# A change to a kernel

A Trainium2 kernel in Tile. Each change is traced through the code before it is run; then its result is given, and at the end why.

## The inputs

From the reference program:

~~~python
D_MODEL = 1024
BATCH = 1
SEQ = 512
DEPTH = 1
DEC_BATCH = 1
DEC_SEQ = 1024
PAST_LEN = 128
D_POOL = D_MODEL // 2
D_RWKV = D_MODEL - D_POOL
POOL_WINDOWS = (2, 4, 8, 16)
N_POOL_GROUPS = len(POOL_WINDOWS)
POOL_GROUP = D_POOL // N_POOL_GROUPS
HEAD_DIM = 64
N_HEADS = D_RWKV // HEAD_DIM
R_DECAY = 64
R_AAA = 64
R_GATE = 160
N_DIR = 2
D_FF = 2816
P_RWKV = 3 * D_RWKV + N_DIR * R_DECAY + N_DIR * R_AAA + R_GATE
P_IN = D_POOL + P_RWKV
N_MOD = 9
RMS_EPS = 1e-6
GN_EPS = 64e-5
L2_EPS = 1e-12
kernel_name = "hybrid_pool_rwkv7_macaron_encoder"
_drawn_inputs = setup_inputs
def setup_inputs(seed: int = 0) -> dict:
    key = jax.random.key(seed)
    ks = iter(jax.random.split(key, 48))
    f32 = jnp.float32
    nrm = lambda shape, scale: scale * jax.random.normal(next(ks), shape, f32)
    L, D, F = DEPTH, D_MODEL, D_FF
    return {
        "x_prompt": nrm((BATCH, SEQ, D), 1.0),
        "x_sample": nrm((DEC_BATCH, DEC_SEQ, D), 1.0),
        "c_prompt": nrm((BATCH, D), 1.0),
        "c_sample": nrm((DEC_BATCH, D), 1.0),
        "ada_w": nrm((L, D, N_MOD * D), 0.5 * D ** -0.5),
        "ada_b": nrm((L, N_MOD * D), 0.01),
        "n1_pre": 1.0 + nrm((L, D), 0.05),
        "n1_post": 1.0 + nrm((L, D), 0.05),
        "f1_w1": nrm((L, D, F), D ** -0.5),
        "f1_w3": nrm((L, D, F), D ** -0.5),
        "f1_w2": nrm((L, F, D), F ** -0.5),
        "nm_pre": 1.0 + nrm((L, D), 0.05),
        "nm_post": 1.0 + nrm((L, D), 0.05),
        "w_in": nrm((L, D, P_IN), D ** -0.5),
        "shift_mu": jax.random.uniform(next(ks), (L, P_RWKV), f32),
        "pool_w": nrm((L, N_POOL_GROUPS, POOL_GROUP, POOL_GROUP), POOL_GROUP ** -0.5),
        "pool_scale": 1.0 + nrm((L, D_POOL), 0.1),
        "w0": -1.0 + nrm((L, N_DIR, D_RWKV), 0.5),
        "w2": nrm((L, N_DIR, R_DECAY, D_RWKV), R_DECAY ** -0.5),
        "a0": nrm((L, N_DIR, D_RWKV), 0.5),
        "a2": nrm((L, N_DIR, R_AAA, D_RWKV), 0.5 * R_AAA ** -0.5),
        "g2": nrm((L, R_GATE, D_RWKV), R_GATE ** -0.5),
        "k_k": 0.85 + nrm((L, D_RWKV), 0.05),
        "k_a": 1.0 + nrm((L, D_RWKV), 0.05),
        "r_k": nrm((L, D_RWKV), 0.5),
        "lnx_g": 1.0 + nrm((L, D_RWKV), 0.05),
        "lnx_b": nrm((L, D_RWKV), 0.01),
        "w_out": nrm((L, D, D), D ** -0.5),
        "n2_pre": 1.0 + nrm((L, D), 0.05),
        "n2_post": 1.0 + nrm((L, D), 0.05),
        "f2_w1": nrm((L, D, F), D ** -0.5),
        "f2_w3": nrm((L, D, F), D ** -0.5),
        "f2_w2": nrm((L, F, D), F ** -0.5),
    }
def setup_inputs(seed=0):
    import zlib
    import numpy as np
    out = dict(_drawn_inputs(seed))
    spreads = {}
    factors = {'ada_b': 4.013,
     'n1_pre': 4.813,
     'n1_post': 6.992,
     'nm_pre': 2.693,
     'nm_post': 3.946,
     'pool_scale': 13.205,
     'w2': 3.737,
     'k_k': 64.0,
     'k_a': 4.307,
     'lnx_g': 64.0,
     'lnx_b': 64.0,
     'n2_pre': 5.64,
     'n2_post': 7.981,
     'w0': 6.266}
    for name, (base, spread) in spreads.items():
        noise = np.random.default_rng([zlib.crc32(name.encode()), seed]).standard_normal(out[name].shape)
        drawn = base * np.exp(spread * noise) if base else spread * noise
        out[name] = __import__('jax').numpy.asarray(drawn.astype(out[name].dtype))
    for name, factor in factors.items():
        out[name] = (out[name] * factor).astype(out[name].dtype)
    return out
~~~

## The kernel

This version passes the check below. Parts that the changes do not touch are left out, as marked.

~~~python
import math
from contextlib import ExitStack
import concourse.bass as bass
import concourse.tile as tile
from concourse import mybir
from concourse.masks import make_identity
from concourse._compat import with_exitstack
F32 = mybir.dt.float32
F32R = mybir.dt.float32r
I32 = mybir.dt.int32
AF = mybir.ActivationFunctionType
ALU = mybir.AluOpType
PSUM = bass.MemoryType.PSUM
DRAM = bass.MemoryType.DRAM
P = 128
D = 1024
KT = D // P
DFF = 2816
NF = DFF // P
TB = 512
L = 64
NC = TB // L
DECAY_C = math.exp(-0.5)
# ... lines 24 to 28 left out
def rev(ap):
    a = [list(x) for x in ap.ap]
    st, n = a[-1]
# ... lines 32 to 34 left out
def encoder_kernel(ctx, tc, x_prompt, x_sample, c_prompt, c_sample, ada_w, ada_b, n1_pre, n1_post,
                   f1_w1, f1_w3, f1_w2, nm_pre, nm_post, w_in, shift_mu, pool_w, pool_scale,
                   w0, w2, a0, a2, g2, k_k, k_a, r_k, lnx_g, lnx_b, w_out,
                   n2_pre, n2_post, f2_w1, f2_w3, f2_w2, y_prompt, y_sample, dbg=None):
    nc = tc.nc
    V, S, G, T = nc.vector, nc.scalar, nc.gpsimd, nc.tensor
# ... lines 41 to 48 left out
    ps = ctx.enter_context(tc.tile_pool(name="pside", bufs=1, space=PSUM))
    dp = ctx.enter_context(tc.tile_pool(name="scratch", bufs=1, space=DRAM))
    def ct(shape, dt=F32, name="c"):
        n = nm(name)
        return cp.tile(shape, dt, name=n, tag=n)
# ... lines 54 to 56 left out
    def mt(shape, tag, bufs, dt=F32, pool=None):
        return (pool or mp).tile(shape, dt, name=nm(tag), tag=tag, bufs=bufs)
    def pt(shape, tag, bufs, pool=None):
        return (pool or pm).tile(shape, F32, name=nm(tag), tag=tag, bufs=bufs)
# ... lines 61 to 65 left out
    def spawn(gen, prio):
        procs.append(Proc(gen, prio))
# ... lines 68 to 91 left out
    def has(*k):
        return lambda: all(x in flags for x in k)
    def mm(out, lhsT, rhs, start=True, stop=True):
        T.matmul(out, lhsT, rhs, start=start, stop=stop, skip_group_check=True)
    def tr(out, in_, ident_):
        T.transpose(out, in_, ident_)
    ident = ct([P, P], name="ident")
    make_identity(nc, ident)
    ones_col = ct([P, 1], name="ones")
    G.memset(ones_col, 1.0)
    bones2 = ct([P, 2], name="bones2")
    G.memset(bones2, 0.0)
    G.memset(bones2[0:64, 0:1], 1.0)
    G.memset(bones2[64:128, 1:2], 1.0)
    bones = ct([P, P], name="bones")
    G.memset(bones, 0.0)
    G.memset(bones[0:64, 0:64], 1.0)
    G.memset(bones[64:128, 64:128], 1.0)
    center = ct([P, P], name="center")
    V.scalar_tensor_tensor(center, bones, -1.0 / 64, ident, ALU.mult, ALU.add)
    mask = ct([P, 2, L], name="mask")
    G.memset(mask, 1.0)
    for half in range(2):
        G.affine_select(out=mask[64 * half:64 * half + 64, 0, :], in_=mask[64 * half:64 * half + 64, 0, :],
                        pattern=[[1, L]], compare_op=ALU.is_gt, fill=0.0, base=0, channel_multiplier=-1)
        G.affine_select(out=mask[64 * half:64 * half + 64, 1, :], in_=mask[64 * half:64 * half + 64, 1, :],
                        pattern=[[1, L]], compare_op=ALU.is_ge, fill=0.0, base=0, channel_multiplier=-1)
    rst = ct([P, TB], name="rst")
    G.memset(rst, 1.0)
    G.memset(rst.rearrange("p (c l) -> p c l", l=L)[:, :, 0:1], 0.0)
    edge = ct([P, 4, 2, PAD], name="edge")
    G.memset(edge, 1.0)
    for gi, w in enumerate(WINDOWS):
        for i in range(w // 2):
# ... lines 126 to 175 stand in the diff
        vec = lambda i: vA[:, 72 + 8 * i:80 + 8 * i].unsqueeze(2).to_broadcast([P, KT, 2])
        lo = modT[:, 16 * g:16 * g + 8, :]
        hi = modT[:, 16 * g + 8:16 * g + 16, :] if g < 4 else None
        pre = lambda o, m, i: V.scalar_tensor_tensor(coef[:, o], m, 1.0, vec(i), ALU.add, ALU.mult)
        post = lambda o, m, i, c: V.scalar_tensor_tensor(coef[:, o], m, c, vec(i), ALU.mult, ALU.mult)
        cpy = lambda o, m: V.tensor_copy(coef[:, o], m)
        if g == 0:
            pre(0, hi, 0)
            cpy(1, lo)
        if g == 1:
            post(2, lo, 1, 0.5)
            cpy(4, hi)
        if g == 2:
            pre(3, lo, 2)
            post(5, hi, 3, 1.0)
        if g == 3:
            cpy(7, lo)
# ... lines 193 to 199 stand in the diff
            if i < len(items):
                g, kt = items[i]
                n = 2048 if g < 4 else 1024
                t = mt([P, 2048], "ada", 3, pool=pool)
                nc.sync.dma_start(t[:, 0:n], ada_w[0, kt * P:(kt + 1) * P, g * 2048:g * 2048 + n])
                tiles[i] = t
        load(0)
        load(1)
        po = mr = None
        for i, (g, kt) in enumerate(items):
            load(i + 2)
            nch = 4 if g < 4 else 2
            if kt == 0:
                po = pt([P, TB], "s0", 1, pool=ps)
            t = tiles.pop(i)
# ... lines 215 to 220 stand in the diff
                    mr = mt([P, TB], "modrow", 1, pool=pool)
                    G.memset(mr, 0.0)
                for j in range(nch):
                    S.activation(mr[32 * j:32 * j + 2, :], po[32 * j:32 * j + 2, :], AF.Copy)
                yield 0, 2500
                pq = pt([P, TB], "s1", 1, pool=ps)
                for i4 in range(4):
                    tr(pq[:, i4 * P:(i4 + 1) * P], mr[:, i4 * P:(i4 + 1) * P], ident)
                msl = slice(16 * g, 16 * g + 4 * nch)
                V.tensor_tensor(modT[:, msl, :].rearrange("p (j i) b -> p j i b", i=4),
                                pq.rearrange("p (i j q) -> p j i q", i=4, j=4)[:, 0:nch, :, 0:2],
                                vA[:, msl].rearrange("p (j i) -> p j i", i=4).unsqueeze(3)
                                .to_broadcast([P, nch, 4, 2]), ALU.add)
                ada_finish(g)
                yield 450, 0
        flags.add(("ada", groups[-1]))
    class WStream:
# ... lines 238 to 240 left out
        def load(self, upto):
            while self.nl <= min(upto, len(self.items) - 1):
                t = mt([P, D], "wraw", 3)
                for d_, s_ in self.items[self.nl](t):
                    nc.sync.dma_start(d_, s_)
                self.raw[self.nl] = t
                self.nl += 1
        def split(self, upto):
            while self.ns <= min(upto, len(self.items) - 1):
                self.load(self.ns)
                t = self.raw.pop(self.ns)
                wh = mt([P, D], "whi", 3, F32R)
                wl = mt([P, D], "wlo", 3, F32R)
                S.activation(wh, t, AF.Copy)
                G.tensor_tensor(wl, t, wh.bitcast(F32), ALU.subtract)
                self.out[self.ns] = (wh, wl)
                self.ns += 1
        def get(self, ahead=2):
# ... lines 259 to 261 left out
            self.load(i + ahead + 3)
# ... lines 263 to 295 left out
    held = set()
# ... lines 297 to 311 left out
    class Sumsq:
        def __init__(self, eng=None):
            self.acc, self.eng = None, eng or V
        def add(self, ap):
            if self.acc is None:
                self.acc = mt([P, TB], "acc", 1)
                S.activation(self.acc, ap, AF.Square)
            else:
                sq = mt([P, TB], "sq", 2)
                S.activation(sq, ap, AF.Square)
                self.eng.tensor_tensor(self.acc, self.acc, sq, ALU.add)
        def finish(self):
            pr = pt([P, TB], "y", 2)
            for j in range(4):
                mm(pr[:, j:j + 1], self.acc[:, j * P:(j + 1) * P], ones_col)
            ms = mt([P, 16], "ms", 2)
            V.tensor_scalar(ms[:, 0:4], pr[:, 0:4], 1.0 / D, RMS_EPS, op0=ALU.mult, op1=ALU.add)
            self.r = rsqrt(ms[:, 0:4], 4, "rstat", 6)
    def bcast(r):
        pb = pt([P, TB], "y", 2)
        for j in range(4):
            tr(pb[:, j * P:(j + 1) * P], r[:, j:j + 1].to_broadcast([P, P]), ident)
        rb = mt([P, TB], "rb", 1)
        S.activation(rb, pb, AF.Copy)
        return rb
    NB = 3
    GROUP = (1, 1, 0)
    xs = [dt_([KT, P, TB], "xs") for _ in range(NB)]
    XIN = (x_sample[0, 0:TB, :], x_sample[0, TB:2 * TB, :], x_prompt[0])
    YOUT = (y_sample[0, 0:TB, :], y_sample[0, TB:2 * TB, :], y_prompt[0])
    stats, hbuf, ybuf = {}, {}, {}
    zq = []
    def xload(src, kt):
        t = mt([P, TB], "xk", 2)
        nc.sync.dma_start(t, src[kt])
        return t
    def xget_of(src):
        nxt = {0: xload(src, 0)}
        def get(kt):
            if kt + 1 < KT:
                nxt[kt + 1] = xload(src, kt + 1)
            return nxt.pop(kt)
        return get
    def h_tiles(key, pool=None):
        hbuf[key] = (mt([P, KT, TB], "hh", 1, F32R, pool), mt([P, KT, TB], "hl", 1, F32R, pool))
        return hbuf[key]
    def prenorm(key, stat, xget, ci, g, pool=None, fast=False):
        yield from take("norm")
        rb = bcast(stat)
        yield 440, 1500
        hh, hl = h_tiles(key, pool)
        if xget is None:
            xget = xget_of(xs[key[1]])
        for kt in range(KT):
            t = mt([P, TB], "sq", 2)
            (V if fast else G).tensor_tensor(t, xget(kt), rb, ALU.mult)
            S.activation(t, t, AF.Identity, bias=coef[:, ci + 1, kt, g:g + 1], scale=coef[:, ci, kt, g:g + 1])
            S.activation(hh[:, kt, :], t, AF.Copy)
            V.tensor_tensor(hl[:, kt, :], t, hh[:, kt, :].bitcast(F32), ALU.subtract)
# ... lines 371 to 398 stand in the diff
        sq.finish()
        stats[("x1", b)] = sq.r
        yield 20, 2000
        flags.add(("x1", b))
    def mm3(out, w, h, sl, first, last):
        (wh, wl), (hh, hl) = w, h
        mm(out, wh[:, sl], hh, start=first, stop=False)
        mm(out, wh[:, sl], hl, start=False, stop=False)
        mm(out, wl[:, sl], hh, start=False, stop=last)
    def dense(out, w, h):
        for kt in range(KT):
            mm3(out, w, (h[0][:, kt, :], h[1][:, kt, :]), slice(kt * P, (kt + 1) * P), kt == 0, kt == KT - 1)
            yield 650, 0
    def post_gen(b, stage, y, sq, ci, last=False):
        g = GROUP[b]
        yield from take("norm")
        sq.finish()
# ... lines 416 to 422 stand in the diff
            V.tensor_tensor(y[:, kt, :], y[:, kt, :], rb, ALU.mult)
            V.scalar_tensor_tensor(y[:, kt, :], y[:, kt, :], coef[:, ci, kt, g:g + 1], xk, ALU.mult, ALU.add)
# ... lines 425 to 443 stand in the diff
        give("acc")
        give("norm")
        flags.add((stage, b))
    def ffn_gen(b, which, key, on_h_free=None, ypool=None):
        yield has(key)
        yield lambda: not zq and "zfin" not in held
        hh, hl = hbuf[key]
        y = None
        gt = {}
        def uv(f):
            pu = pt([P, TB], "u", 1)
            yield from dense(pu, ws.get(), (hh, hl))
            s = mt([P, TB], "s", 1)
            S.activation(s, pu, AF.Silu)
            pv_ = pt([P, TB], "v", 1)
            yield from dense(pv_, ws.get(), (hh, hl))
            V.tensor_tensor(s, s, pv_, ALU.mult)
            gh = mt([P, TB], "gh", 4, F32R)
            gl = mt([P, TB], "gl", 4, F32R)
            S.activation(gh, s, AF.Copy)
            V.tensor_tensor(gl, s, gh.bitcast(F32), ALU.subtract)
            gt[f] = (gh, gl)
        sq = Sumsq()
        def yacc(c):
            nonlocal y
            if c == 0:
                y = mt([P, KT, TB], "y", 1, pool=ypool)
            wa = ws.get()
            wb = ws.get(1)
            for d in range(KT):
                py = pt([P, TB], "y", 2)
                sl = slice(d * P, (d + 1) * P)
                mm3(py, wa, gt[2 * c], sl, True, False)
                mm3(py, wb, gt[2 * c + 1], sl, False, True)
                if c == 0:
                    S.activation(y[:, d, :], py, AF.Copy)
                else:
                    V.tensor_tensor(y[:, d, :], y[:, d, :], py, ALU.add)
                if c == NF // 2 - 1:
                    sq.add(y[:, d, :])
# ... lines 484 to 490 left out
            yield from uv(2 * c + 1)
        if on_h_free:
            on_h_free()
        yield from yacc(NCH - 2)
        yield from take("acc")
        yield from yacc(NCH - 1)
        ybuf[(which, b)] = y
        spawn(post_gen(b, "x%d" % (2 if which == 1 else 4), y, sq, 2 if which == 1 else 8, last=(which == 2)), 1)
    GT = (TB, 2 * TB)
# ... lines 500 to 510 stand in the diff
        return {"zraw": ("zraw", NAHEAD), "zout": ("zout", 3), "zsum": ("zsum", 2), "zsq": ("zsq", 1)}
    def z_finish(g, blocks, kind, j, zt, zw_, gt):
        TT = GT[g]
        NTT = TT // P
        Z = zs[g]
        mid = zt[:, PAD:PAD + TT] if kind != "gw" else None
        if kind == "p":
            w_ = WINDOWS[j]
            cur = zt
# ... lines 520 to 533 left out
            for i, b in enumerate(blocks):
                pz = pt([P, TB], "y", 2)
                mm(pz, gt["w"][:, 2, j * P:(j + 1) * P], zt[:, PAD + i * TB:PAD + (i + 1) * TB])
                o = mt([P, TB], "sq", 2)
                S.activation(o, pz, AF.Copy, scale=pscale[:, j:j + 1])
# ... lines 539 to 541 left out
        if kind == "gw":
            for jj in range(4):
                for i, b in enumerate(blocks):
                    pg = pt([P, TB], "y", 2)
                    sl = slice(jj * P, (jj + 1) * P)
                    ts = slice(i * TB, (i + 1) * TB)
                    mm(pg, gt["w"][:, 0, sl], gt["g"][:, ts], stop=False)
                    mm(pg, gt["w"][96:128, 1, sl], gt["g2"][96:128, ts], start=False)
                    o = mt([P, TB], "sq", 2)
                    S.activation(o, pg, AF.Copy)
                    nc.sync.dma_start(Z["g"][jj][:, ts], o)
# ... lines 553 to 562 left out
        S.activation(out[pr], mid[pr], AF.Copy, scale=mcol1)
# ... lines 564 to 574 left out
        if kind == "k":
            kr = zw_("zsum")[:, 0:TT]
            S.activation(kr, out, AF.Copy, scale=kkv[:, j:j + 1])
            sq = zw_("zsq")
# ... lines 579 to 590 left out
            for i, b in enumerate(blocks):
                pb = pt([P, TB], "y", 2)
                for t4 in range(4):
                    tt = i * 4 + t4
# ... lines 595 to 611 left out
    def z_gen(g, order, blocks, keys, zp, on_h_free=None):
# ... lines 613 to 619 left out
        for oi, x in enumerate(order):
# ... lines 621 to 638 left out
            for i in todo:
                yield has(keys[i])
                pz = pt([P, TB], "u" if (x[1] + i) % 2 == 0 else "v", 1)
                yield from dense(pz, w, hbuf[keys[i]])
                S.activation(zt[:, PAD + i * TB:PAD + (i + 1) * TB], pz, AF.Copy)
# ... lines 644 to 648 left out
    class ScanBufs:
        def __init__(self, sp):
            self.sp = sp
            f = lambda shape, n: sp.tile(shape, F32, name=nm(n), tag=n, bufs=1)
            self.AR = f([P, 2, 2, 4, 2, L], "AR")
            self.BKt = f([P, 2, 2, 4, P], "BKt")
            self.UV = f([P, 2, 2, 4, 2, L], "UV")
            self.MM = f([P, 32, 2, L], "MM")
# ... lines 657 to 659 left out
            self.Pt = f([P, 2, 2, 4, L + 1], "Pt")
            self.bank = [ps.tile([P, TB], F32, name=nm("sb"), tag=f"s{d}", bufs=1) for d in range(2)]
            G.memset(self.SBD, 0.0)
            G.memset(self.Pt, 1.0)
            self.yT, self.bq = {}, {}
    GL = 4 * L
    def st_(sb, shape, tag, bufs=1):
        return sb.sp.tile(shape, F32, name=nm(tag), tag=tag, bufs=bufs)
    def cview(ap):
        a = [list(x) for x in ap.ap]
        s_, n_ = a[-1]
        return bass.AP(tensor=ap.tensor, offset=ap.offset, ap=a[:-1] + [[s_ * L, n_ // L], [s_, L]])
    def scan_prep(sb, g):
        nblk = GT[g] // GL
        nh = nblk // 2
        Z = zs[g]
        AR, BKt, UV, MM, Pt = sb.AR, sb.BKt, sb.UV, sb.MM, sb.Pt
        XG, NX = sb.NXG[0:64], sb.NXG[64:128]
        rd = (lambda ap: ap, rev)
        groups = [(p, hf, gi) for p in range(4) for hf in range(nh) for gi in range(2)]
        def load(n):
            if n >= len(groups):
                return None
            p, hf, gi = groups[n]
# ... lines 684 to 693 stand in the diff
                    nc.sync.dma_start(ld[k_][:, d, :], Z[k_][p][:, toks[d]])
            ld["vp"] = st_(sb, [P, 2, L + GL], "vp")
            G.memset(ld["vp"][:, :, 0:L], 0.0)
            nc.sync.dma_start(ld["vp"][:, 0, L:], Z["v"][p][:, toks[0]])
            ld["vin"] = st_(sb, [P, GL], "vin")
            nc.sync.dma_start(ld["vin"], Z["v"][p][:, toks[1]])
            return ld
# ... lines 701 to 706 stand in the diff
                if p >= 1:
                    yield has(("post", g, p - 1))
                sb.bq[p] = st_(sb, [P, GT[g]], "bq")
# ... lines 710 to 782 stand in the diff
            V.transpose(NX[32:64], MM[32:64, :, 0, 32:64].rearrange("p u t -> p t u"))
            yield 0, 2300
            for j in range(30, 0, -1):
                k_ = 31 - j
                tmp = sb.iw[64:128]
                t3 = tmp[:, 0:k_ * j].rearrange("p (t s) -> p t s", s=j)
# ... lines 789 to 795 stand in the diff
            V.transpose(MM[32:64, :, 0, 32:64].rearrange("p u t -> p t u"), NX[32:64])
            V.transpose(MM[0:32, :, 0, 0:32].rearrange("p u t -> p t u"), NX[0:32])
            yield 0, 3000
            for b in range(2):
                pg = pt([P, TB], "sM", 2, pool=ps)
                for u in range(16):
                    mm(pg[32:64, u * 32:u * 32 + 32], MM[0:32, 16 * b + u, 0, 32:64], XG[0:32, 16 * b + u, :])
                S.activation(XG[32:64, 16 * b:16 * b + 16].rearrange("p u i -> p (u i)"), pg[32:64, :], AF.Copy)
                yield 350, 600
            for b in range(2):
                pe = pt([P, TB], "sM", 2, pool=ps)
                for u in range(16):
                    mm(pe[0:32, u * 32:u * 32 + 32], XG[32:64, 16 * b + u, :], MM[32:64, 16 * b + u, 0, 32:64])
                S.activation(MM[0:32, 16 * b:16 * b + 16, 0, 32:64], pe[0:32, :].rearrange("p (u i) -> p u i", i=32),
                             AF.Copy)
                flags.add(("inv", g, m, b))
                yield 550, 600
    def scan_state(sb, g, d):
        nblk = GT[g] // GL
        nh = nblk // 2
        AR, BKt, UV, MM, SBD, Pt, bank = sb.AR, sb.BKt, sb.UV, sb.MM, sb.SBD, sb.Pt, sb.bank[d]
        Wp = bank[0:64, 0:P]
        Up = bank[0:64, P:2 * P]
        for p in range(4):
            for hf in range(nh):
                m = p * nh + hf
                for c8 in range(8):
                    gi, c = c8 // 4, c8 % 4
                    if c == 0:
                        yield has(("inv", g, m, gi))
                    zero = hf == 0 and c8 == 0
                    lastc = hf == nh - 1 and c8 == 7
                    us = [gi * 16 + d * 8 + h * 4 + c for h in range(2)]
                    if not zero:
                        mm(Wp, AR[:, gi, d, c, 0, :], SBD[:, d, :], stop=False)
                    for h in range(2):
                        mm(Wp[:, h * L:(h + 1) * L], MM[64:128, us[h], 0, :], UV[64:128, gi, d, c, h, :], start=zero)
                    wsb = sb.iw[0:64, d * P:(d + 1) * P]
                    S.activation(wsb, Wp, AF.Copy)
                    if not zero and not lastc:
                        s0p = st_(sb, [P, P], f"s0p{d}")
                        G.tensor_scalar(s0p, SBD[:, d, :], Pt[:, gi, d, c, L:L + 1], 0.0, op0=ALU.mult, op1=ALU.add)
                    yield (270 if zero else 480), 700
                    for h in range(2):
                        mm(Up[:, h * L:(h + 1) * L], MM[0:64, us[h], 0, :], wsb[:, h * L:(h + 1) * L])
# ... lines 841 to 872 left out
    def scan_post(sb, g):
        nblk = GT[g] // GL
        nh = nblk // 2
        Z = zs[g]
        for p in range(4):
            for t in range(nh, nblk):
                m = p * nh + t // 2
                yield has(("st", g, m, t % 2, 0), ("st", g, m, t % 2, 1))
                for gb in (t, nblk - 1 - t):
# ... lines 882 to 891 left out
                    sq = st_(sb, [P, GL], "psq")
# ... lines 893 to 909 left out
                    V.tensor_tensor(y, y, pr[:, 0:GL], ALU.mult)
                    V.tensor_scalar(y, y, lgv[:, p:p + 1], lbv[:, p:p + 1], op0=ALU.mult, op1=ALU.add)
                    G.tensor_tensor(y, y, vt, ALU.add)
                    G.tensor_tensor(y, y, gt_, ALU.mult)
                    b, o = (2, gb * GL) if g == 0 else (gb // 2, (gb % 2) * GL)
                    nc.sync.dma_start(ms_[b][4 + p][:, o:o + GL], y)
# ... lines 916 to 918 left out
    def mload_gen(b, key, pool=None):
        yield has(("m", GROUP[b]))
        yield from take("norm")
        hh, hl = h_tiles(key, pool)
        xget = xget_of(ms_[b])
        for kt in range(KT):
            t = xget(kt)
            S.activation(hh[:, kt, :], t, AF.Copy)
            V.tensor_tensor(hl[:, kt, :], t, hh[:, kt, :].bitcast(F32), ALU.subtract)
            yield 0, 800
        give("norm")
        flags.add(key)
    def wout_gen(b, key, on_h_free=None, ypool=None):
        yield has(key)
        yield from take("acc")
        y = None
        sq = Sumsq()
        for j in range(KT):
            pz = pt([P, TB], "u" if j % 2 == 0 else "v", 1)
            yield from dense(pz, ws.get(), hbuf[key])
            if y is None:
                y = mt([P, KT, TB], "y", 1, pool=ypool)
            S.activation(y[:, j, :], pz, AF.Copy)
            sq.add(y[:, j, :])
# ... lines 943 to 945 left out
        spawn(post_gen(b, "x3", y, sq, 5), 1)
    def seq(*gens):
        for f in gens:
            yield from f()
    def then(cond, fn):
        yield cond
        yield from fn()
    def ysrc(which, b):
        y = ybuf[(which, b)]
# ... lines 955 to 964 stand in the diff
                          lambda: xin_gen(2, ap)), 2)
                yield from ffn_gen(0, 1, ("h1", 0))
                spawn(then(has(("x2", 0)), lambda: prenorm(("hm", 0), stats[("x2", 0)], None, 3, 1)), 1)
                yield from ffn_gen(1, 1, ("h1", 1))
                flags.add("A")
            spawn(mainA(), 3)
            run_until(has("A", ("x1", 2)))
        with tc.tile_pool(name="zpool", bufs=1, reuse_waits="tile") as zp:
            spawn(then(has(("x2", 1)), lambda: prenorm(("hm", 1), stats[("x2", 1)], ysrc(1, 1), 3, 1, ep, True)), 0)
            def free_z():
                spawn(prenorm(("h1", 2), stats[("x1", 2)], None, 0, 0, None, True), 1)
# ... lines 976 to 978 left out
            spawn(mainB(), 3)
            run_until(has("B", ("z", 1)))
    with tc.tile_pool(name="late", bufs=1, reuse_waits="tile") as lp:
        sb = ScanBufs(lp)
        def scans(g):
            spawn(scan_state(sb, g, 0), 0)
            spawn(scan_state(sb, g, 1), 0)
            spawn(scan_post(sb, g), 1)
            spawn(scan_prep(sb, g), 2)
        def mainC():
            yield from ffn_gen(2, 1, ("h1", 2))
            spawn(then(has(("x2", 2)), lambda: prenorm(("hm", 2), stats[("x2", 2)], ysrc(1, 2), 3, 0)), 1)
            yield from z_gen(0, zoP, [2], [("hm", 2)], None)
            spawn(mload_gen(0, ("m", 0, "h")), 1)
            yield from wout_gen(0, ("m", 0, "h"))
            spawn(then(has(("x3", 0)), lambda: prenorm(("h2", 0), stats[("x3", 0)], ysrc(0, 0), 6, 1)), 1)
            yield from ffn_gen(0, 2, ("h2", 0), lambda: spawn(mload_gen(1, ("m", 1, "h")), 1))
            flags.add("D")
        scans(1)
        spawn(mainC(), 3)
        run_until(has(("m", 1)))
        scans(0)
        run_until(has(("m", 0)))
    with tc.tile_pool(name="tail", bufs=1, reuse_waits="tile") as tp:
        def mainE():
            yield has("D")
            spawn(mload_gen(2, ("m", 2, "h"), tp), 1)
            yield from wout_gen(1, ("m", 1, "h"))
            spawn(then(has(("x3", 1)), lambda: prenorm(("h2", 1), stats[("x3", 1)], ysrc(0, 1), 6, 1)), 1)
            yield from wout_gen(2, ("m", 2, "h"), None, tp)
            spawn(then(has(("x3", 2)), lambda: prenorm(("h2", 2), stats[("x3", 2)], ysrc(0, 2), 6, 0, tp)), 1)
# ... lines 1010 to 1036 left out
~~~

## The check

Each version is built for the chip and then run in the instruction-level simulator with its race detector on. The run must end, and the outputs must be finite and agree with the reference within bounds. A version can fail by a data race, a semaphore race, a deadlock, NaN or inf, wrong values, a read of memory that it has not written, or a refusal by the build. The simulator fills memory that was never written with NaN and refuses most reads of bytes that still belong to an earlier tile. Tile gives a tile its slot at its first write; tiles of one tag take their slots in the order in which the code first writes them, while other ready work may be reordered; a deadlock over slots is found when the kernel is built.

## Change 1, to the kernel above

~~~diff
--- before.py
+++ after.py
@@ -126,50 +126,58 @@
             G.memset(edge[:, gi, 0, i:i + 1], float(w) / float(w // 2 + i))
         for i in range(w // 2 - 1):
             G.memset(edge[:, gi, 1, i:i + 1], float(w) / float(w - 1 - i))
-    rowsA = mt([P, P], "sq", 2)
-    rowsB = mt([P, P], "sq", 2)
-    G.memset(rowsA, 0.0)
-    G.memset(rowsB, 0.0)
+    sc = ct([P, KT, 2], name="silu_c")
+    rowsC = mt([P, P], "sq", 2)
     def rows_in(dst, r0, ap, n):
-        nc.sync.dma_start(dst[r0:r0 + n, :], ap.rearrange("(r q) -> r q", q=P))
-    rows_in(rowsB, 56, c_prompt[0], 8)
-    rows_in(rowsB, 64, c_sample[0], 8)
-    rows_in(rowsA, 0, ada_b[0], 72)
-    for i, v in enumerate((n1_pre, n1_post, nm_pre, nm_post, n2_pre, n2_post)):
-        rows_in(rowsA, 72 + 8 * i, v[0], 8)
-    rows_in(rowsB, 0, shift_mu[0, 0:15 * P], 15)
-    nc.sync.dma_start(rowsB[15:16, 0:32], shift_mu[0:1, 15 * P:15 * P + 32])
-    rows_in(rowsB, 16, pool_scale[0], 4)
-    rows_in(rowsB, 20, w0[0].rearrange("d q -> (d q)"), 8)
-    rows_in(rowsB, 28, a0[0].rearrange("d q -> (d q)"), 8)
-    for i, v in enumerate((k_k, k_a, r_k, lnx_g, lnx_b)):
-        rows_in(rowsB, 36 + 4 * i, v[0], 4)
-    pv = pt([P, TB], "y", 2)
-    tr(pv[:, 0:P], rowsB, ident)
-    tr(pv[:, P:2 * P], rowsA, ident)
+        nc.scalar.dma_start(dst[r0:r0 + n, :], ap.rearrange("(r q) -> r q", q=P))
+    rows_in(rowsC, 0, c_prompt[0], 8)
+    rows_in(rowsC, 8, c_sample[0], 8)
+    pc_ = pt([P, TB], "y", 2)
+    tr(pc_[:, 0:16], rowsC[0:16, :], ident[0:16, 0:16])
+    S.activation(sc.rearrange("p k b -> p b k"), pc_[:, 0:16].rearrange("p (b k) -> p b k", b=2), AF.Silu)
     vB = ct([P, P], name="vB")
     vA = ct([P, P], name="vA")
-    V.tensor_copy(vB, pv[:, 0:P])
-    V.tensor_copy(vA, pv[:, P:2 * P])
     mu, pscale = vB[:, 0:16], vB[:, 16:20]
-    w0v, a0v = vB[:, 20:28], vB[:, 28:36]
     kkv, kav, rkv, lgv, lbv = (vB[:, 36 + 4 * i:40 + 4 * i] for i in range(5))
-    sc = ct([P, KT, 2], name="silu_c")
-    S.activation(sc.rearrange("p k b -> p b k"), vB[:, 56:72].rearrange("p (b k) -> p b k", b=2), AF.Silu)
     mu1 = ct([P, 16], name="mu1")
-    V.tensor_scalar(mu1, mu, -1.0, 1.0, op0=ALU.mult, op1=ALU.add)
     muh = ct([P, 16], name="muh")
-    V.tensor_scalar(muh, mu, 0.5, None, op0=ALU.mult)
     w0h = ct([P, 16], name="w0h")
-    V.tensor_scalar(w0h, vB[:, 20:36], 0.5, None, op0=ALU.mult)
     kah = ct([P, 4], name="kah")
-    V.tensor_scalar(kah, kav, 0.5, None, op0=ALU.mult)
     kam = ct([P, 4], name="kam")
-    V.tensor_scalar(kam, kav, -0.5, 1.0, op0=ALU.mult, op1=ALU.add)
     w2s = ct([P, TB], name="w2s")
-    nc.sync.dma_start(w2s, w2[0].rearrange("d r f -> (d r) f"))
     a2s = ct([P, TB], name="a2s")
-    nc.sync.dma_start(a2s, a2[0].rearrange("d r f -> (d r) f"))
+    g2mu1 = ct([P, 1], name="g2mu1")
+    g2muh = ct([P, 1], name="g2muh")
+    def vectors():
+        rowsA = mt([P, P], "s", 1)
+        rowsB = mt([P, P], "rb", 1)
+        G.memset(rowsA, 0.0)
+        G.memset(rowsB, 0.0)
+        rows_in(rowsA, 0, ada_b[0], 72)
+        for i, v in enumerate((n1_pre, n1_post, nm_pre, nm_post, n2_pre, n2_post)):
+            rows_in(rowsA, 72 + 8 * i, v[0], 8)
+        rows_in(rowsB, 0, shift_mu[0, 0:15 * P], 15)
+        nc.scalar.dma_start(rowsB[15:16, 0:32], shift_mu[0:1, 15 * P:15 * P + 32])
+        rows_in(rowsB, 16, pool_scale[0], 4)
+        rows_in(rowsB, 20, w0[0].rearrange("d q -> (d q)"), 8)
+        rows_in(rowsB, 28, a0[0].rearrange("d q -> (d q)"), 8)
+        for i, v in enumerate((k_k, k_a, r_k, lnx_g, lnx_b)):
+            rows_in(rowsB, 36 + 4 * i, v[0], 4)
+        nc.scalar.dma_start(w2s, w2[0].rearrange("d r f -> (d r) f"))
+        nc.scalar.dma_start(a2s, a2[0].rearrange("d r f -> (d r) f"))
+        nc.scalar.dma_start(g2mu1[96:128, 0:1], shift_mu[0, 15 * P:15 * P + 32].rearrange("(p o) -> p o", o=1))
+        pv = pt([P, TB], "y", 2)
+        tr(pv[:, 0:P], rowsB, ident)
+        tr(pv[:, P:2 * P], rowsA, ident)
+        V.tensor_copy(vA, pv[:, P:2 * P])
+        V.tensor_copy(vB, pv[:, 0:P])
+        V.tensor_scalar(mu1, mu, -1.0, 1.0, op0=ALU.mult, op1=ALU.add)
+        V.tensor_scalar(muh, mu, 0.5, None, op0=ALU.mult)
+        V.tensor_scalar(w0h, vB[:, 20:36], 0.5, None, op0=ALU.mult)
+        V.tensor_scalar(kah, kav, 0.5, None, op0=ALU.mult)
+        V.tensor_scalar(kam, kav, -0.5, 1.0, op0=ALU.mult, op1=ALU.add)
+        V.tensor_scalar(g2muh[96:128], g2mu1[96:128], 0.5, None, op0=ALU.mult)
+        V.tensor_scalar(g2mu1[96:128], g2mu1[96:128], -1.0, 1.0, op0=ALU.mult, op1=ALU.add)
     modT = ct([P, 72, 2], name="modT")
     coef = ct([P, 9, KT, 2], name="coef")
     def ada_finish(g):
@@ -193,7 +201,7 @@
             pre(6, hi, 4)
         if g == 4:
             post(8, lo, 5, 0.5)
-    def ada_gen(pool, groups, lag):
+    def ada_gen(pool, groups, lag, hook=None):
         items = [(g, kt) for g in groups for kt in range(KT)]
         tiles = {}
         def load(i):
@@ -215,6 +223,8 @@
             for j in range(nch):
                 mm(po[32 * j:32 * j + 2, :], sc[:, kt, :], t[:, j * TB:(j + 1) * TB],
                    start=(kt == 0), stop=(kt == KT - 1))
+            if hook and i == 1:
+                hook()
             yield 250 * nch, lag
             if kt == KT - 1:
                 if mr is None:
@@ -371,28 +381,36 @@
             yield 0, 1300
         give("norm")
         flags.add(key)
-    def xin_gen(b, pool):
+    def xin_gen(b, pool, keep=None):
         acc = mt([P, TB], "xacc", 1, pool=pool)
-        for tt in range(4):
+        def load(tt):
             xt = mt([P, D], "xst", 2, pool=pool)
             nc.sync.dma_start(xt, XIN[b][tt * P:(tt + 1) * P, :])
+            return xt
+        nxt = load(0)
+        yield 0, 6000
+        for tt in range(4):
+            xt, nxt = nxt, (load(tt + 1) if tt < 3 else None)
             tsl = slice(tt * P, (tt + 1) * P)
             for hf in range(2):
                 px = pt([P, TB], "sM", 2, pool=ps)
                 for k4 in range(4):
                     kt = hf * 4 + k4
                     tr(px[:, k4 * P:(k4 + 1) * P], xt[:, kt * P:(kt + 1) * P], ident)
-                xo = mt([P, 4, P], "xk", 2)
-                V.tensor_copy(xo.rearrange("p k t -> p (k t)"), px)
-                nc.sync.dma_start(xs[b][hf * 4:hf * 4 + 4, :, tsl].rearrange("k p t -> p k t"), xo)
-                sq = mt([P, TB], "sq", 2)
-                S.activation(sq, px, AF.Square)
-                G.tensor_tensor(sq[:, 0:256], sq[:, 0:256], sq[:, 256:512], ALU.add)
+                if keep is not None:
+                    xo = keep[:, hf * 4:hf * 4 + 4, tsl]
+                else:
+                    xo = mt([P, 4, P], "xk", 2)
+                S.activation(xo, px.rearrange("p (k t) -> p k t", t=P), AF.Copy)
+                nc.scalar.dma_start(xs[b][hf * 4:hf * 4 + 4, :, tsl].rearrange("k p t -> p k t"), xo)
+                sq = mt([P, 4, P], "sq", 2)
+                V.tensor_tensor(sq, xo, xo, ALU.mult)
+                V.tensor_tensor(sq[:, 0:2, :], sq[:, 0:2, :], sq[:, 2:4, :], ALU.add)
                 if hf == 0:
-                    G.tensor_tensor(acc[:, tsl], sq[:, 0:P], sq[:, P:2 * P], ALU.add)
+                    V.tensor_tensor(acc[:, tsl], sq[:, 0, :], sq[:, 1, :], ALU.add)
                 else:
-                    G.tensor_tensor(sq[:, 0:P], sq[:, 0:P], sq[:, P:2 * P], ALU.add)
-                    G.tensor_tensor(acc[:, tsl], acc[:, tsl], sq[:, 0:P], ALU.add)
+                    V.tensor_tensor(sq[:, 0, :], sq[:, 0, :], sq[:, 1, :], ALU.add)
+                    V.tensor_tensor(acc[:, tsl], acc[:, tsl], sq[:, 0, :], ALU.add)
                 yield 440, 1500
         sq = Sumsq()
         sq.acc = acc
@@ -416,7 +434,7 @@
         yield 20, 2200
         rb = bcast(sq.r)
         yield 440, 1300
-        sq2 = Sumsq(G)
+        sq2 = Sumsq()
         xget = xget_of(xs[b])
         for kt in range(KT):
             xk = xget(kt)
@@ -425,19 +443,20 @@
             if not last:
                 nc.sync.dma_start(xs[b][kt], y[:, kt, :])
                 sq2.add(y[:, kt, :])
-            yield 0, 1300
+                yield 0, 1900
+            else:
+                yield 0, 1400
+                px = pt([P, TB], "y", 2)
+                for tt in range(4):
+                    tr(px[:, tt * P:(tt + 1) * P], y[:, kt, tt * P:(tt + 1) * P], ident)
+                xt = mt([P, 4, P], "sq", 2)
+                S.activation(xt.rearrange("p t f -> p (t f)"), px, AF.Copy)
+                nc.sync.dma_start(YOUT[b][:, kt * P:(kt + 1) * P].rearrange("(t p) f -> p t f", p=P), xt)
+                yield 440, 0
         if last:
-            for tt in range(4):
-                for hf in range(2):
-                    xt = mt([P, TB], "xk", 2)
-                    px = pt([P, TB], "y", 2)
-                    for k4 in range(4):
-                        kt = hf * 4 + k4
-                        tr(px[:, k4 * P:(k4 + 1) * P], y[:, kt, tt * P:(tt + 1) * P], ident)
-                    S.activation(xt, px, AF.Copy)
-                    nc.sync.dma_start(YOUT[b][tt * P:(tt + 1) * P, hf * TB:(hf + 1) * TB], xt)
-                    yield 440, 300
+            pass
         else:
+            yield 0, 1500
             sq2.finish()
             stats[(stage, b)] = sq2.r
             yield 20, 1500
@@ -500,11 +519,6 @@
     zs = [{k: dt_([n, P, GT[g]], f"z{k}{g}") for k, n in
            (("r", 4), ("k", 4), ("v", 4), ("kk", 4), ("w", 1), ("a", 1), ("g", 4))} for g in range(2)]
     ms_ = [dt_([KT, P, TB], f"m{b}") for b in range(NB)]
-    g2mu1 = ct([P, 1], name="g2mu1")
-    g2muh = ct([P, 1], name="g2muh")
-    nc.sync.dma_start(g2mu1[96:128, 0:1], shift_mu[0, 15 * P:15 * P + 32].rearrange("(p o) -> p o", o=1))
-    V.tensor_scalar(g2muh[96:128], g2mu1[96:128], 0.5, None, op0=ALU.mult)
-    V.tensor_scalar(g2mu1[96:128], g2mu1[96:128], -1.0, 1.0, op0=ALU.mult, op1=ALU.add)
     def z_tags(zp):
         if zp is None:
             return {"zraw": ("gh", 4), "zout": ("gl", 4), "zsum": ("gl", 4), "zsq": ("acc", 1)}
@@ -684,10 +698,10 @@
             ld = {}
             t = 2 * hf + gi
             toks = [slice(b * GL, (b + 1) * GL) for b in (t, nblk - 1 - t)]
-            for k_ in ("w", "a"):
-                ld[k_] = st_(sb, [P, GL], "in_" + k_)
+            ld["wa"] = st_(sb, [P, 2, GL], "in_wa")
+            for i, k_ in enumerate(("w", "a")):
                 for d in range(2):
-                    nc.sync.dma_start(ld[k_][64 * d:64 * d + 64, :], Z[k_][0][64 * d:64 * d + 64, toks[d]])
+                    nc.sync.dma_start(ld["wa"][64 * d:64 * d + 64, i, :], Z[k_][0][64 * d:64 * d + 64, toks[d]])
             for k_ in ("k", "kk", "r"):
                 ld[k_] = st_(sb, [P, 2, GL], "in_" + k_)
                 for d in range(2):
@@ -701,6 +715,7 @@
         yield has(("z", g))
         ld = load(0)
         yield 0, 4000
+        flat = lambda x: x.rearrange("p d l -> p (d l)")
         for n, (p, hf, gi) in enumerate(groups):
             m = p * nh + hf
             if hf == 0 and gi == 0:
@@ -710,73 +725,81 @@
                 sb.yT[p] = st_(sb, [P, GT[g]], "yT")
             t = 2 * hf + gi
             blks = (t, nblk - 1 - t)
-            if m > 0 or gi < 0:
-                yield has(("st", g, m - 1, gi, 0), ("st", g, m - 1, gi, 1))
             G.tensor_copy(ld["vp"][:, 1, L:], rev(ld["vin"][:, :]))
             fs = slice(p * P, (p + 1) * P)
             sg = st_(sb, [P, 2, GL], "sg")
             ta = st_(sb, [P, 2, GL], "ta")
-            for dst, wt, key, o in ((sg, w2s, "w", 0), (ta, a2s, "a", 8)):
+            for i, (dst, wt, o) in enumerate(((sg, w2s, 0), (ta, a2s, 8))):
                 for d in range(2):
                     rows = slice(64 * d, 64 * d + 64)
                     pl = pt([P, TB], "sM", 2, pool=ps)
-                    mm(pl[:, 0:GL], wt[rows, fs], ld[key][rows, :])
-                    S.activation(rd[d](dst[:, d, :]), pl[:, 0:GL], AF.Tanh,
+                    mm(pl[:, 0:GL], wt[rows, fs], ld["wa"][rows, i, :])
+                    S.activation(dst[:, d, :], pl[:, 0:GL], AF.Tanh,
                                  bias=w0h[:, o + 4 * d + p:o + 4 * d + p + 1], scale=0.5)
                 yield 860, 1000
             cs = st_(sb, [P, 2, GL], "cs")
-            flat = lambda x: x.rearrange("p d l -> p (d l)")
             V.tensor_scalar(sg, sg, 0.5, 0.5, op0=ALU.mult, op1=ALU.add)
-            V.tensor_tensor_scan(flat(cs), rst, flat(sg), 0.0, ALU.mult, ALU.add)
-            yield 0, 1800
-            Ptg = Pt[:, gi].rearrange("p d c l -> p (d c) l")
-            S.activation(Ptg[:, :, 1:], flat(cs).rearrange("p (c l) -> p c l", l=L), AF.Exp, scale=-DECAY_C)
+            for d in range(2):
+                V.tensor_tensor_scan(rd[d](cs[:, d, :]), rst[:, 0:GL], rd[d](sg[:, d, :]), 0.0, ALU.mult, ALU.add)
+            kd = ld["wa"]
+            G.tensor_scalar(kd, ta, kah[:, p:p + 1], kam[:, p:p + 1], op0=ALU.mult, op1=ALU.add)
+            yield 0, 2000
             pinv = sg
             S.activation(flat(pinv), flat(cs), AF.Exp, scale=DECAY_C)
-            kd = cs
-            G.tensor_scalar(kd, ta, kah[:, p:p + 1], kam[:, p:p + 1], op0=ALU.mult, op1=ALU.add)
+            G.tensor_tensor(flat(kd), flat(kd), flat(ld["k"]), ALU.mult)
+            V.scalar_tensor_tensor(flat(ta), flat(ta), 1.0, flat(ld["kk"]), ALU.add, ALU.mult)
+            yield 0, 2500
+            BK = st_(sb, [P, 4, 2, L], "BK")
+            def bk(d):
+                V.scalar_tensor_tensor(BK[:, :, 0, :], cview(rd[d](ta[:, d, :])), 0.5, cview(rd[d](pinv[:, d, :])),
+                                       ALU.mult, ALU.mult)
+                V.tensor_tensor(BK[:, :, 1, :], cview(rd[d](kd[:, d, :])), cview(rd[d](pinv[:, d, :])), ALU.mult)
+            bk(0)
             for d in range(2):
-                G.tensor_tensor(kd[:, d, :], kd[:, d, :], rd[d](ld["k"][:, d, :]), ALU.mult)
-                V.scalar_tensor_tensor(ta[:, d, :], ta[:, d, :], 1.0, rd[d](ld["kk"][:, d, :]), ALU.add, ALU.mult)
-            yield 0, 2500
+                q = sb.bq[p][:, blks[d] * GL:(blks[d] + 1) * GL]
+                if t >= nh:
+                    tq = ta[:, 0, :]
+                    V.scalar_tensor_tensor(tq, kd[:, d, :], rkv[:, p:p + 1], ld["r"][:, d, :], ALU.mult, ALU.mult)
+                    G.tensor_tensor(q, q, tq, ALU.add)
+                else:
+                    V.scalar_tensor_tensor(q, kd[:, d, :], rkv[:, p:p + 1], ld["r"][:, d, :], ALU.mult, ALU.mult)
+            yield 0, 2000
+            if m > 0:
+                yield has(("st", g, m - 1, gi, 0), ("st", g, m - 1, gi, 1))
             for d in range(2):
-                BK = st_(sb, [P, 4, 2, L], "BK")
+                S.activation(Pt[:, gi, d, :, 1:], cview(rd[d](cs[:, d, :])), AF.Exp, scale=-DECAY_C)
+            for d in range(2):
                 kk, r = rd[d](ld["kk"][:, d, :]), rd[d](ld["r"][:, d, :])
                 V.scalar_tensor_tensor(AR[:, gi, d, :, 0, :], cview(kk), -1.0, Pt[:, gi, d, :, 0:L], ALU.mult, ALU.mult)
                 V.tensor_tensor(AR[:, gi, d, :, 1, :], cview(r), Pt[:, gi, d, :, 1:], ALU.mult)
-                V.scalar_tensor_tensor(BK[:, :, 0, :], cview(ta[:, d, :]), 0.5, cview(pinv[:, d, :]),
-                                       ALU.mult, ALU.mult)
-                G.tensor_tensor(BK[:, :, 1, :], cview(kd[:, d, :]), cview(pinv[:, d, :]), ALU.mult)
-                yield 0, 1400
-                q = sb.bq[p][:, blks[d] * GL:(blks[d] + 1) * GL]
-                if t >= nh:
-                    V.scalar_tensor_tensor(ta[:, d, :], kd[:, d, :], rkv[:, p:p + 1], r, ALU.mult, ALU.mult)
-                    G.tensor_tensor(q, q, rd[d](ta[:, d, :]), ALU.add)
-                else:
-                    V.scalar_tensor_tensor(rd[d](q), kd[:, d, :], rkv[:, p:p + 1], r, ALU.mult, ALU.mult)
+            for d in range(2):
                 pk = pt([P, TB], "sM", 2, pool=ps)
                 for c in range(4):
                     tr(pk[:, c * P:(c + 1) * P], BK[:, c, :, :].rearrange("p s l -> p (s l)"), ident)
                 S.activation(BKt[:, gi, d].rearrange("p c f -> p (c f)"), pk, AF.Copy)
-                yield 440, 600
+                yield 440, 500
                 pk = pt([P, TB], "sM", 2, pool=ps)
                 for c in range(4):
                     tr(pk[:, c * P:(c + 1) * P], ld["vp"][:, d, c * L:c * L + P], ident)
                 S.activation(UV[64:128, gi, d].rearrange("p c h f -> p (c h f)"), pk[64:128, :], AF.Copy)
-                yield 440, 600
+                yield 440, 500
                 pM = [pt([P, TB], "sM", 2, pool=ps) for h in range(2)]
                 for c in range(4):
                     for h in range(2):
                         hs_ = slice(64 * h, 64 * h + 64)
                         mm(pM[h][:, c * P:(c + 1) * P], BK[hs_, c, :, :].rearrange("p s l -> p (s l)"),
                            AR[hs_, gi, d, c, :, :].rearrange("p s l -> p (s l)"))
+                if d == 0:
+                    bk(1)
                 for h in range(2):
                     u0 = gi * 16 + d * 8 + h * 4
                     V.tensor_tensor(MM[:, u0:u0 + 4].rearrange("p c s l -> p c (s l)"),
                                     pM[h].rearrange("p (c f) -> p c f", f=P),
                                     mask.rearrange("p s l -> p (s l)").unsqueeze(1).to_broadcast([P, 4, P]), ALU.mult)
-                yield 900, 1300
-            ld = load(n + 1)
+                if d == 0:
+                    nld = load(n + 1)
+                yield 1700, 1500
+            ld = nld
             if gi == 0:
                 continue
             V.transpose(NX[0:32], MM[0:32, :, 0, 0:32].rearrange("p u t -> p t u"))
@@ -789,7 +812,8 @@
                 V.tensor_tensor(t3, NX[:, j:j + 1, 0:j].to_broadcast([64, k_, j]),
                                 NX[:, j + 1:32, j:j + 1].to_broadcast([64, k_, j]), ALU.mult)
                 V.tensor_tensor(NX[:, j + 1:32, 0:j], NX[:, j + 1:32, 0:j], t3, ALU.add)
-                yield 0, 150 + 2 * k_ * j
+                if j % 3 == 1:
+                    yield 0, 3 * (180 + 2 * k_ * j)
             nxd = NX.rearrange("p t s -> p (t s)")
             V.memset(bass.AP(tensor=nxd.tensor, offset=nxd.offset, ap=[list(nxd.ap[0]), [33, 32]]), 1.0)
             V.transpose(XG[0:32].rearrange("p u i -> p i u"), NX[0:32].rearrange("p t s -> p s t"))
@@ -955,10 +979,12 @@
         return lambda kt: y[:, kt, :]
     with tc.tile_pool(name="early", bufs=1, reuse_waits="tile") as ep:
         with tc.tile_pool(name="ada", bufs=1, reuse_waits="tile") as ap:
-            spawn(xin_gen(0, ap), 1)
-            spawn(ada_gen(ap, [0], 0), 2)
+            xy = mt([P, KT, TB], "y", 1)
+            spawn(xin_gen(0, ap, xy), 1)
+            spawn(ada_gen(ap, [0], 0, vectors), 2)
             run_until(has(("x1", 0), ("ada", 0)))
-            spawn(then(has(("x1", 0)), lambda: prenorm(("h1", 0), stats[("x1", 0)], None, 0, 1, None, True)), 0)
+            spawn(then(has(("x1", 0)), lambda: prenorm(("h1", 0), stats[("x1", 0)], lambda kt: xy[:, kt, :], 0, 1,
+                                                       None, True)), 0)
             def mainA():
                 spawn(seq(lambda: ada_gen(ap, [1, 2, 3, 4], 5000), lambda: xin_gen(1, ap),
                           lambda: prenorm(("h1", 1), stats[("x1", 1)], None, 0, 1, ep),
~~~

### Trace

1. The hunks, in order.
- Setup: `rowsC` [128,128] (tag "sq") and PSUM `pc_` (tag "y") feed `sc`. The other vector loads move into `vectors()`, with tags "s", "rb" and PSUM "y", and DMAs on `nc.scalar`.
- `ada_gen`: gains `hook`, called at `i == 1`.
- `xin_gen`: prefetches "xst" (2 slots). `xo` is a slice of `keep` or an "xk" tile, and the squares move to VectorE.
- `post_gen`: `sq2` moves to V. The output transpose runs per `kt`, with tag "sq" and PSUM "y".
- `g2mu1` and `g2muh` move into `vectors()`.
- `load`: "in_w" and "in_a" merge into "in_wa" [128,2,256].
- `scan_prep`: data stays in token order, `kd` reuses `ld["wa"]`, and one `BK` serves a group. The "st" yield moves down, `load(n + 1)` moves up, and the inversion yields thin out.
- Main: `xy` (tag "y", SBUF, 1 slot) feeds the first `prenorm`.

2. `rowsC` has no memset. Is an unwritten byte read? The two `rows_in` calls fill rows 0:8 and 8:16, 128 columns each. `tr(pc_[:, 0:16], rowsC[0:16, :], ident[0:16, 0:16])` reads exactly those rows, and the Silu reads `pc_[:, 0:16]` only. Column `b*8+k` holds prompt for b=0 and sample for b=1, the former order of `vB[:, 56:72]`. ScalarE may read PSUM.

3. Is `vA` written before its first read? Items of group 0 run i=0..7. The hook fires at i=1, and `vA[:, msl]` and `ada_finish` are read at kt=7. The printed readers of `mu1`, `w0h`, `kah`, `w2s` and `pscale` lie in `z_finish` and `scan_prep`, traced after `run_until(has(("x1", 0), ("ada", 0)))`. The line of `z_finish` that names `g2mu1` is left out. `rowsA` and `rowsB` are zeroed first and last read by the two `tr` calls inside `vectors()`, so "s" and "rb" are free before `bcast` and `uv` write them. The second `ada_gen` has `hook=None`. The Trainium skill, in "DMA: Bandwidth & Descriptors", gives ACT a hardware DMA queue for plain copies, and these fp32 copies cast nothing.

4. "xst" by hand. `load(0)` takes slot A. At tt=0, `load(1)` takes B. At tt=1, `load(2)` needs A, whose eight transposes were traced at tt=0. At tt=2, `load(3)` needs B, read at tt=1. At tt=3 nothing loads. No cycle forms.

5. `xy` coverage. hf 0 and 1 give kt 0:4 and 4:8, and tt 0..3 gives columns 0:512, so all of `xy[:, kt, :]` is written before ("x1", 0) is set. Its last readers are the `xs` store and `prenorm`. The next "y" tile is first written in `yacc(0)`, behind `has(("h1", 0))`, which follows those readers. The tag already holds 8×512×4 = 16 KiB, so no space is added. `px` now has one reader, ScalarE. The sum is (sq0+sq2)+(sq1+sq3), as with the flat slices 0:256 and 256:512.

6. Last stage of `post_gen`. For kt=0, `px[:, tt*128:...]` holds token `tt*128+p` on partition p with features 0:128. The destination `"(t p) f -> p t f"` of `YOUT[b][:, 0:128]` puts token `t*128+p` there. kt=7 covers features 896:1024. `px` and `xt` are written and read between two yields, so neither holds a slot across another generator's work.

7. Orientation in `scan_prep`. `sg` and `ta` are now in token order for both d. For d=1 the scan reads `rev(sg)`, writes `rev(cs)`, and takes `rst[:, 0:256]` unreversed. The resets fall at scan steps 0, 64, 128 and 192, that is tokens 255, 191, 127 and 63, which are the chunk starts of the reversed stream. `pinv`, `kd * ld["k"]` and `(ta+1) * ld["kk"]` pair token with token. `bk(d)` and the `Pt` Exp apply `cview(rd[d](...))`, giving steps [-64,4],[-1,64] for d=1, so `BK`, `Pt` and `AR` hold the former scan-order values. The exponent stays below 64×0.607 ≈ 38.8, finite in fp32. The Trainium skill does not say whether `tensor_tensor_scan` takes a negative step. Its two inputs start at partition 0 together.

8. `kd = ld["wa"]` overwrites the matmul operand. All four `mm(pl..., ld["wa"][rows, i, :])` are traced earlier on the same tile, so Tile orders the GpSimd write after them. The four DMAs cover partitions 0:64 and 64:128 for i=0 and 1.

9. `tq = ta[:, 0, :]`: is live data destroyed? `bk(0)` is traced before it and is the last reader of half 0. `bk(1)` reads `ta[:, 1, :]`, which is untouched. For g=1 (nblk=4, nh=2), t=0 writes blocks 0 and 3, t=1 writes 1 and 2, t=2 adds to 2 and 1, and t=3 adds to 3 and 0. For g=0, t=0 writes 0 and 1, and t=1 adds to 1 and 0. Every add meets a written block, and the second write of `tq` follows the first `G.tensor_tensor(q, q, tq)` in trace order.

10. The moved "st" yield. Before it the code writes `vp`, `sg`, `ta`, `cs`, `kd`, `BK` and `bq`. The printed part of `scan_state` binds `AR, BKt, UV, MM, SBD, Pt, bank` and `iw`, none of those. `Pt`, `AR`, `BKt`, `UV` and `MM` are all written after the yield. A new `bq` stays behind `has(("post", g, p - 1))`. Lines 841 to 872 are left out.

11. One `BK` for both directions. The d=0 transposes and the eight `pM` matmuls are traced before `bk(1)`, and the d=1 readers after it. Reads and writes alternate correctly on one tile.

12. `nld = load(n + 1)` at d=0, all tags with one slot. "in_wa" is last read in `bk(1)`, traced just before. "in_k", "in_kk", "in_r" and "vin" are finished earlier. `vp` is not finished: `tr(pk..., ld["vp"][:, d, ...])` for d=1 is traced after the new tile's `G.memset` and DMA. Does that close a cycle? The new `vp` gets its slot at its first write, which needs the old tile's release. The d=1 transposes need the old `vp`, filled long before, and an "sM" slot. The earlier "sM" tiles are freed by the `MM` multiplies on V and the copies on S, and these do not need the new `vp`. Its first reader comes in group n+1. GpSimd and sync work of other generators traced in between may pass the held write, since Tile reorders ready work. `ld` is rebound only after d=1, so the old tile is the one read. For the last group `load` returns None and is not used.

13. Thinner yields. j=30..1 still runs every step, and `tmp` stays on `iw[64:128]` while `wsb` uses `iw[0:64]`. Only the interleaving changes.

14. Weighing. No step shows a certain fault. The riskiest new access is the early refill of the single `vp` slot, which would show as a deadlock at build. It is closed by `ld = nld` coming after the d=1 loop and by no d=1 instruction depending on the new tile. The reversed scan operand is a smaller, possible refusal. The version is expected to pass.

Verdict before the run: it passes the check (chance of passing: 72 in 100).

### Result

The version deadlocked.

~~~text
DeadlockException: Deadlock detected!
Tile vp1554_8890 (needed by I-8891, InstMemset from kernel.py::710) is waiting for a slot of tag 'vp' of pool 'late' (bufs=1); all of that tag's slots are held by vp1471_8222.
If the tiles on a line above must be live at the same time, raise bufs= for their tag or give some of them another tag.
  line 1059, in kernel: with _tile.TileContext(nc) as tc:
~~~

## Trying a fix

The message says that `vp1554_8890`, first written by I-8891, the memset at line 710, waits for the one `vp` slot, held by `vp1471_8222`. The changed `nld = load(n + 1)` runs at `d == 0`. There it issues `G.memset(ld["vp"][:, :, 0:L], 0.0)` for group n+1 while group n's `ld["vp"][:, 1, ...]` transposes, which the old slot's release needs, are traced only at `d == 1`, after a yield. Step 12 saw this order but trusted other work to pass the memset; likely PE work ahead of those transposes waits for GpSimd work behind it. A repair has to put the memset after the last `vp` read. `in_wa`, `in_k`, `in_kk`, `in_r` and `vin` have no later reader and may stay early, so only `vp` moves, without a second slot's space.

~~~diff
--- before.py
+++ after.py
@@ -707,12 +707,18 @@
                 for d in range(2):
                     nc.sync.dma_start(ld[k_][:, d, :], Z[k_][p][:, toks[d]])
-            ld["vp"] = st_(sb, [P, 2, L + GL], "vp")
-            G.memset(ld["vp"][:, :, 0:L], 0.0)
-            nc.sync.dma_start(ld["vp"][:, 0, L:], Z["v"][p][:, toks[0]])
             ld["vin"] = st_(sb, [P, GL], "vin")
             nc.sync.dma_start(ld["vin"], Z["v"][p][:, toks[1]])
             return ld
+        def load_vp(x, n):
+            if x is None:
+                return
+            p, hf, gi = groups[n]
+            t = 2 * hf + gi
+            x["vp"] = st_(sb, [P, 2, L + GL], "vp")
+            G.memset(x["vp"][:, :, 0:L], 0.0)
+            nc.sync.dma_start(x["vp"][:, 0, L:], Z["v"][p][:, t * GL:(t + 1) * GL])
         yield has(("z", g))
         ld = load(0)
+        load_vp(ld, 0)
         yield 0, 4000
         flat = lambda x: x.rearrange("p d l -> p (d l)")
@@ -801,4 +807,5 @@
                 yield 1700, 1500
             ld = nld
+            load_vp(ld, n + 1)
             if gi == 0:
                 continue
~~~

`load_vp` now runs after the `d` loop, so every reader of the old `vp` is traced before the new memset, as before the change. Group 0 gets its own call, and the last group passes `None`. The first `vp` read of group n+1 still follows the memset and the DMA. No tile is added, so the space total stays. What remains is a second fault hidden by the deadlock, such as the reversed scan operands or an ordering against left-out lines; this lowers the chance moderately. Chance of passing: 77 in 100.

The patched version passed the check.

The pass confirms that moving the `vp` memset and its DMA behind the `d` loop removes the slot deadlock; the patched version was not run on a chip. It cures the fault and keeps the other loads early, giving up only the early `vp` fill. The try's "likely PE work ahead of those transposes" was a guess, and the pass does not single it out.

## Why change 1 failed

The rule is that a one-slot tag allows a new tile's first write only after the old tile's last use, so no such use may wait, directly or through other work, for anything held up by that write. Placing all those uses, and everything they wait for, ahead of the write in the code makes sure of this. The message names the two `vp` tiles, not the work that kept the old tile's last uses from being issued. It comes from the slot being given at the first write, with `bufs=1` as the default of `st_`. Before the change, `ld = load(n + 1)` stood after the whole `for d` loop, which protected both `vp` transposes.

On a chip. The build stops while the instructions are being ordered, so no program exists and nothing reaches a chip.

The trace in hindsight. Step 12 found the overlap ("`vp` is not finished") and dismissed it: "GpSimd and sync work of other generators traced in between may pass the held write, since Tile reorders ready work." It assumed that all the work which the d=1 transposes need stays ready. It checked only the "sM" tiles of its own group, although `yield 1700, 1500` follows `nld = load(n + 1)` and lets other generators trace work in between. Step 14 repeated the error: `ld = nld` after the loop settles which tile d=1 reads, not whether a slot is free. The patched version keeps the other hunks and passes.

To carry over. When a prefetch is moved up into a loop, list every tag it allocates with its `bufs` and check, for each one-slot tag, whether all uses of the current tile are written in the code before the new tile's first write. Where one is written after it, the order is safe only if that use and everything it waits for, the work of other generators included, can be issued while the new write is held. Where that cannot be shown, move the new write behind the last use or give the tag another slot.
